# A change to a kernel

A Trainium2 kernel in raw Bass. Each change is traced through the code before it is run; then its result is given, and at the end why.

## The inputs

From the reference program:

~~~python
D_MODEL = 1024
BATCH = 1
SEQ = 256
DEPTH = 1
DEC_BATCH = 8
DEC_SEQ = 4
PAST_LEN = 2048
PAGE_SIZE = 128
GDN_HEADS = 8
GDN_DK = 128
GDN_DV = 128
GDN_CONV = 4
GDN_CHUNK = 64
QK_W = GDN_HEADS * GDN_DK
V_W = GDN_HEADS * GDN_DV
QKV_W = 2 * QK_W + V_W
CONF_DIM = D_MODEL
CONF_WIDTH = 31
MEM_LEN = 256
XA_HEADS = 4
XA_DH = D_MODEL // XA_HEADS
N_EXPERTS = 32
TOP_K = 4
D_FF = D_MODEL
SWIGLU_ALPHA = 1.702
SWIGLU_LIMIT = 7.0
SPLITS = (QKV_W, QKV_W + V_W, QKV_W + V_W + GDN_HEADS, QKV_W + V_W + 2 * GDN_HEADS,
          QKV_W + V_W + 2 * GDN_HEADS + 2 * CONF_DIM)
N_IN = SPLITS[-1] + 2 * D_MODEL
kernel_name = "hybrid_gdn_conformer_memxattn_moe_step"
~~~

The reference program's inputs, by name, type and shape:

~~~text
x_prompt: float32 [1, 256, 1024]
x_sample: float32 [8, 4, 1024]
mem_prompt: float32 [1, 256, 1024]
state_gdn: float32 [1, 8, 8, 128, 128]
state_gdn_conv: float32 [1, 8, 3, 3072]
state_conf_conv: float32 [1, 8, 30, 1024]
cache_mem_k: float32 [1, 8, 256, 4, 256]
cache_mem_v: float32 [1, 8, 256, 4, 256]
norm_mix: float32 [1, 1024]
w_in: float32 [1, 1024, 8208]
gdn_conv_w: float32 [1, 4, 3072]
gdn_a_log: float32 [1, 8]
gdn_dt_bias: float32 [1, 8]
gdn_norm: float32 [1, 128]
gdn_o: float32 [1, 1024, 1024]
conf_conv_w: float32 [1, 31, 1024]
conf_conv_b: float32 [1, 1024]
conf_ln_g: float32 [1, 1024]
conf_ln_b: float32 [1, 1024]
conf_pw2: float32 [1, 1024, 1024]
conf_pw2_b: float32 [1, 1024]
w_out: float32 [1, 1024, 1024]
norm_xa: float32 [1, 1024]
norm_mem: float32 [1, 1024]
xa_q: float32 [1, 1024, 1024]
xa_kv: float32 [1, 1024, 2048]
xa_o: float32 [1, 1024, 1024]
norm_ffn: float32 [1, 1024]
router_w: float32 [1, 1024, 32]
router_b: float32 [1, 32]
moe_w1: float32 [1, 32, 1024, 2048]
moe_b1: float32 [1, 32, 2048]
moe_w2: float32 [1, 32, 1024, 1024]
moe_b2: float32 [1, 32, 1024]
norm_final: float32 [1024]
~~~

## The kernel

This version passes the check below. Parts that the changes do not touch are left out, as marked.

~~~python
from contextlib import ExitStack
import concourse.bass as bass
from concourse import mybir
F32 = mybir.dt.float32
I32 = mybir.dt.int32
BF16 = mybir.dt.bfloat16
ALU = mybir.AluOpType
ACT = mybir.ActivationFunctionType
AX = mybir.AxisListType.X
P = 128
D = 1024
KC = D // P
SEQ, NB, DT = 256, 8, 4
NS = NB * DT
T = SEQ + NS
TT = (T + P - 1) // P
TROWS = [P, P, NS]
# ... lines 18 to 27 left out
E, TOPK = 32, 4
FC = D // P
CAP = 64
# ... lines 31 to 34 left out
def build(nc, d):
    with ExitStack() as ctx:
        def sb(name, shape, dt=F32):
            return ctx.enter_context(nc.sbuf_tensor(name, shape, dt))
        def sem(name):
            return ctx.enter_context(nc.semaphore(name))
        bank = [ctx.enter_context(nc.psum_tensor(f"bank{i}", [P, 512], F32)) for i in range(8)]
        ident = sb("ident", [P, P])
        ones = sb("ones", [P, P])
# ... lines 44 to 47 left out
        pick = sb("pick", [P, 4 * H - 1])
        slot_id = sb("slot_id", [P, CAP])
        slot_int = sb("slot_int", [P, CAP], I32)
# ... lines 51 to 53 left out
        rbias = sb("rbias", [P, E])
        w_ab = sb("w_ab", [P, KC, 2 * H])
        w_router = sb("w_router", [P, KC, E])
        ring = sb("ring", [P, RING, 2048])
        xT = sb("xT", [P, KC, T])
        hT = sb("hT", [P, KC, T])
        arena = sb("arena", [P, 19200])
        SC = sb("SC", [P, 3, T])
        sg = sb("sg", [P, 2, T])
        rounds = sb("rounds", [1, 2, E], I32)
        wide_rows = sb("wide_rows", [P, 2, TT * P])
        A_QKV, A_Z = 0, QC * GLEN
        A_CV = A_Z + KC * T
        A_SA = A_CV + KC * CLEN
        A_SB = A_SA + KC * T
        assert A_SB + KC * T <= 19200
        def at(off, *shape):
            n = 1
            for s in shape:
                n *= s
            v = arena[:, off:off + n]
            if len(shape) == 2:
                return v.rearrange("p (a b) -> p a b", a=shape[0])
            if len(shape) == 3:
                return v.rearrange("p (a b c) -> p a b c", a=shape[0], b=shape[1])
            return v
# ... lines 80 to 82 left out
        gate_a = at(A_SA, KC, T)
# ... lines 84 to 95 left out
        def vec(name, k):
            return prm[:, VEC[name] + k:VEC[name] + k + 1]
# ... lines 98 to 112 left out
        pieces, NP = [], {}
# ... lines 114 to 139 left out
        SLOT = [n % 5 if n < N_LATE else LATE[(n - N_LATE) % len(LATE)] for n in range(PRE)]
# ... lines 141 to 150 left out
        ld_x, ld_par, ld_conf, ld_gdn, ld_small = [sem(f"ld_{n}") for n in ("x", "par", "conf", "gdn", "small")]
        ld_mem, ld_state, masks_made, pads_made, tr_done, proj_done = [
            sem(n) for n in ["ld_mem", "ld_state", "masks_made", "pads_made", "tr_done", "proj_done"]]
        sq_made, sq_used, root_in, root_made, norm_made, act_self = [
            sem(n) for n in ["sq_made", "sq_used", "root_in", "root_made", "norm_made", "act_self"]]
        dve_self, pool_self, sig_made, acc_made, ab_done, ab_dve = [
            sem(n) for n in ["dve_self", "pool_self", "sig_made", "acc_made", "ab_done", "ab_dve"]]
# ... lines 158 to 162 left out
        stores, conf_tail_made, gdn_tail_made, taps_made, conf_made, conv_made = [
            sem(n) for n in ["stores", "conf_tail_made", "gdn_tail_made", "taps_made", "conf_made", "conv_made"]]
# ... lines 165 to 168 left out
        gc_read, unit_made, o_made, scores_done, max_made, exp_made = [
            sem(n) for n in ["gc_read", "unit_made", "o_made", "scores_done", "max_made", "exp_made"]]
        probs_made, pt_done, pt_made, xo_done, xo_made, s_scores = [
            sem(n) for n in ["probs_made", "pt_done", "pt_made", "xo_done", "xo_made", "s_scores"]]
        sT_unused, v_used, logits_done, chosen_made, counts_done, rounds_made = [
            sem(n) for n in ["sT_unused", "v_used", "logits_done", "chosen_made", "counts_done", "rounds_made"]]
        p_made, xg_done, xg_evac, gate_made, sigm_made, act_made = [
            sem(n) for n in ["p_made", "xg_done", "xg_evac", "gate_made", "sigm_made", "act_made"]]
        scat_done, scat_add, ex_self, ex_pe, ex_dve, ex_actv = [
            sem(n) for n in ["scat_done", "scat_add", "ex_self", "ex_pe", "ex_dve", "ex_actv"]]
        b1_made, which_made, hi_made, gates_made, gates_T_done, gates_T_made, b2_done = [
            sem(n) for n in ["b1_made", "which_made", "hi_made", "gates_made", "gates_T_done", "gates_T_made", "b2_done"]]
        hot_made, turned, hot_T_made, gate_slot_made, pick_made, act_turned, act_T_made, ld_b1 = [
            sem(n) for n in ["hot_made", "turned", "hot_T_made", "gate_slot_made", "pick_made", "act_turned",
                             "act_T_made", "ld_b1"]]
        b2_added, ld_b2, yhi_evac, ylo_made = [sem(n) for n in ["b2_added", "ld_b2", "yhi_evac", "ylo_made"]]
        scores_rows, decay_in, decay_exp, xt_start = [sem(n) for n in ["scores_rows", "decay_in", "decay_exp", "xt_start"]]
        rows_done, kv_turned, spread_made, decayed_states, st_prompt = [
            sem(n) for n in ["rows_done", "kv_turned", "spread_made", "decayed_states", "st_prompt"]]
# ... lines 188 to 193 stand in the diff
            n = {}
            def link(ins, signal=None, value=None, wait=True, lag=0):
                to = s if signal is None else signal
                n[to.name] = n.get(to.name, 0) + 1
                ins.then_inc(to, 1)
                if wait:
                    eng.wait_ge(to, n[to.name] - lag if value is None else value)
# ... lines 201 to 219 left out
        conf_rows = at(A_Z, D)
        gdn_rows = at(A_SA, QC * P)
        N_IN_JOBS = len(in_jobs)
# ... lines 223 to 229 stand in the diff
            if shape is None:
# ... lines 231 to 234 left out
        J_QKV, J_O, J_OUT, J_XQ, J_XO = 0, 24, 32, 40, 48
# ... lines 236 to 245 left out
        def job_ready(eng, j):
            eng.wait_ge(proj_done, j + 1)
        def job_left(eng, j):
            eng.wait_ge(proj_free[j % 4], j // 4 + 1)
        def proj_bank(j):
            return bank[j % 4][:, 0:T]
# ... lines 252 to 286 left out
        def half(off, *shape):
            n = 1
            for x in shape:
                n *= x
            v = arena[:, off:off + (n + 1) // 2].bitcast(BF16)[:, 0:n]
            if len(shape) == 2:
                return v.rearrange("p (a b) -> p a b", a=shape[0])
            return v
# ... lines 295 to 302 left out
        xq, xo = at(10240, KC, T), at(12544, KC, T)
# ... lines 304 to 307 left out
        xq_pad = at(2048, NB, KC, NS)
# ... lines 309 to 315 stand in the diff
        ex_off = at(3904, E)
        ex_place = at(3936, TT)
        ident_b, slot_pair = half(3940, P), at(4004, 2 * CAP)
        gates_hl = half(4132, TT * E, 2)
        hot_in, hot_out = half(4228, TT, CAP), half(4324, TT, 2 * CAP)
        gate_sel, gate_parts, gate_slot = half(4516, TT, 2), at(4520, 2), at(4522, 1)
        xg = at(4608, KC, CAP)
        gate_, lin_, sig_, act_ = [at(5120 + 512 * i, 512) for i in range(4)]
        act_T = at(7168, 4, P)
        y_hi, y_lo = half(7680, 512), half(7936, 512)
        hot_T = [half(8192 + 144 * i, T) for i in range(2)]
        pick_b1, which = half(8480, CAP), at(8512, E)
        ex_xg, ex_y, ex_cg = at(8544, KC, CAP), at(9056, 512), at(9568, T)
# ... lines 329 to 337 stand in the diff
            if n < SIG_GLU:
# ... lines 339 to 356 left out
        def flat3(ap):
            return ap.rearrange("p k n -> p (k n)")
# ... lines 359 to 374 left out
        tile_cols = [slice(0, P), slice(P, 2 * P), slice(2 * P, T)]
# ... lines 376 to 391 left out
        def _(pe):
            mm, tp = nc.tensor.matmul, nc.tensor.transpose
            tr = [0]
            def turn(srcs, rows=None, step_=None):
                n = tr[0]
                tr[0] += 1
                if n >= 2:
                    pe.wait_ge(tr_free[n % 2], n // 2)
                c = 0
                for src, r in srcs:
                    m_ = src.shape[1]
                    last = tp(bank[4 + n % 2][0:m_, c:c + r], src, ident[0:r, 0:r])
                    c += r
                last.then_inc(tr_done, 1)
            sq = [0]
            def sum_squares(b, n=KC, cols_=T, lag=0):
                for k in range(n):
                    pe.wait_ge(sq_made, sq[0] + 1)
                    mm(bank[b][:, 0:cols_], ones[:, :], SC[:, sq[0] % 2, 0:cols_],
                       start=(k == 0), stop=(k == n - 1)).then_inc(sq_used, 1)
# ... lines 412 to 421 stand in the diff
            def sum_square(k):
                pe.wait_ge(sq_made, sq[0] + 1)
# ... lines 424 to 440 stand in the diff
                START_AT[key] = mark[0]
# ... lines 442 to 715 left out
            project(J_O, "gdn_o", lambda k: qkv[:, 2 * H + k, 0:T])
            for key in JOB:
# ... lines 718 to 726 stand in the diff
                h, t = u // 2, u % 2
# ... lines 728 to 795 left out
            for c in range(XC):
# ... lines 797 to 813 stand in the diff
                for i in range(t):
                    mm(bank[7][0:r, E * t:E * (t + 1)], ones[:, 0:r], chosen[:, i, :], start=(i == 0), stop=False)
                mm(bank[7][0:r, E * t:E * (t + 1)], causal[0:r, 0, 0:r], chosen[0:r, t, :], start=(t == 0), stop=True)
            for t in range(TT):
# ... lines 818 to 839 stand in the diff
                                      start=(n == 0 and k == 0 and t == 0), stop=(n == 1 and k == KC - 1 and t == TT - 1),
                                      skip_group_check=True)
                last.then_inc(signal, 1)
# ... lines 843 to 877 left out
            def scatter(e, c):
                if c == 0:
                    pe.wait_ge(hot_T_made, e + 1)
                    pe.wait_ge(ylo_made, e + 1)
                if c >= 4:
                    pe.wait_ge(scat_add, e * 8 + (c - 3))
                out = bank[SCATTER[c % 4]][:, 0:T]
                f_ = slice(P * (c % 4), P * (c % 4 + 1))
                mm(out, y_hi[:, f_], hot_T[c // 4], start=True, stop=False)
                mm(out, y_lo[:, f_], hot_T[c // 4], start=False, stop=True).then_inc(scat_done, 1)
# ... lines 888 to 922 left out
            def expert(e, first, last_one):
                pe.wait_ge(xg_evac, e + 1)
                pe.wait_ge(pick_made, e + 1)
                hidden_bias()
                for k in range(KC):
                    hidden(e, k, xg).then_inc(w_free, 1)
# ... lines 929 to 948 stand in the diff
            with pe.Fori(2, E - 1) as e:
                extra(e, False)
# ... lines 951 to 963 stand in the diff
                before = [m for m in range(n) if SLOT[m] == SLOT[n]]
                if before:
                    sp.wait_ge(*piece_read(before[-1]))
                elif SLOT[n] in GDN_SLOTS:
                    sp.wait_ge(o_made, H)
                if n == 2:
                    sp.wait_ge(ld_par, 16 * 13)
                    sp.wait_ge(ld_gdn, 16)
                dst = ring[:, SLOT[n], :]
# ... lines 973 to 985 left out
            def first_ready(i):
                if w_slot(i) in MEM_SLOTS:
                    sp.wait_ge(stores, 48)
                    sp.wait_ge(xo_made, 2 * XH)
                else:
                    sp.wait_ge(*piece_read(LAST[w_slot(i)]))
# ... lines 992 to 997 stand in the diff
            own(pool.memset(ident[:, :], 0.0))
            own(pool.affine_select(out=ident[:, :], in_=ident[:, :], compare_op=ALU.not_equal, fill=1.0,
                                   base=0, pattern=[[-1, P]], channel_multiplier=1))
            own(pool.memset(ones[:, :], 1.0), masks_made)
            own(pool.memset(level_mask[:, :, :], 0.0))
            for l in range(LEVELS):
# ... lines 1004 to 1006 left out
                own(pool.affine_select(out=m, in_=m, compare_op=ALU.is_ge, fill=0.0, base=0,
                                       pattern=[[-2 * s, P // (2 * s)], [0, s]], channel_multiplier=1))
                own(pool.affine_select(out=m, in_=m, compare_op=ALU.is_ge, fill=0.0, base=s - 1,
                                       pattern=[[2 * s, P // (2 * s)], [0, s]], channel_multiplier=-1))
            own(pool.memset(causal[:, :, :], 0.0))
            own(pool.memset(causal[:, 0, :], 1.0))
            own(pool.affine_select(out=causal[:, 0, :], in_=causal[:, 0, :], compare_op=ALU.is_ge, fill=0.0,
                                   base=0, pattern=[[1, P]], channel_multiplier=-1))
# ... lines 1015 to 1017 left out
            own(pool.affine_select(out=batch_of[:, :], in_=batch_of[:, :], compare_op=ALU.is_ge, fill=0.0,
                                   base=0, pattern=[[-DT, NB]], channel_multiplier=1))
            own(pool.affine_select(out=batch_of[:, :], in_=batch_of[:, :], compare_op=ALU.is_ge, fill=0.0,
# ... lines 1021 to 1027 stand in the diff
            own(pool.memset(small[:, :], 0.0), masks_made)
            own(pool.memset(cvx[:, :, 0:CM], 0.0), pads_made)
            pool.wait_ge(tr_free[0], 3)
            pool.wait_ge(tr_free[1], 3)
# ... lines 1032 to 1065 left out
            states_out(H - 1)
# ... lines 1067 to 1076 stand in the diff
            for j in range(4):
# ... lines 1078 to 1091 stand in the diff
            V = nc.vector
            tt, ts, stt, cp = V.tensor_tensor, V.tensor_scalar, V.scalar_tensor_tensor, V.tensor_copy
            sq, root, norm = [0], [0], [0]
            def root_of(b, scale, eps, cols_=T):
                root[0] += 1
                ts(SC[:, 2, 0:cols_], b[:, 0:cols_], scale, eps, ALU.mult, ALU.add).then_inc(root_in, 1)
                dve.wait_ge(root_made, root[0])
                return V.reciprocal(SC[:, 2, 0:cols_], SC[:, 2, 0:cols_])
# ... lines 1100 to 1105 left out
            def rms(gain, b=6):
                sq[0] += KC
                dve.wait_ge(sq_used, sq[0])
                own(root_of(bank[b], 1.0 / D, 1e-6))
                normed(lambda k: xT[:, k, :], gain, lambda k: hT[:, k, :])
# ... lines 1111 to 1357 left out
            for n in range(H):
# ... lines 1359 to 1362 left out
                own(tt(qkv[:, m, 0:T], qkv[:, m, 0:T], zs[:, n, :], ALU.mult), o_made, wait=False)
            for c in range(KC):
                j = J_O + c
# ... lines 1366 to 1378 stand in the diff
                own(ts(stat[:, u:u + 1], stat[:, 32 + u:33 + u], -sc, None, ALU.mult), max_made)
            def divide(u, p_):
                dve.wait_ge(exp_made, u + 1)
# ... lines 1382 to 1389 stand in the diff
            def read_keys(b, i):
# ... lines 1391 to 1407 left out
            dve.wait_ge(s_scores, NB)
# ... lines 1409 to 1412 left out
            for b in range(NB):
# ... lines 1414 to 1495 stand in the diff
                link(ts(gate_, bank[1][:, :], 7.0, None, ALU.min), first_sig)
                link(ts(lin_, bank[2][:, :], 7.0, -7.0, ALU.min, ALU.max))
                link(stt(lin_, lin_, 1.0, gate_, ALU.add, ALU.mult))
# ... lines 1499 to 1540 left out
            def expert(e, first, last_one, at_):
# ... lines 1542 to 1549 left out
                        dve.wait_ge(s, v)
# ... lines 1551 to 1562 stand in the diff
                    dve.wait_ge(w_free, e * EPI + 1)
                    choose_bias(e + 1).then_inc(pick_made, 1)
# ... lines 1565 to 1568 left out
                if not last_one:
                    dve.wait_ge(xg_done, e + 2)
                    cp(flat3(xg), bank[0][:, 0:KC * CAP]).then_inc(xg_evac, 1)
                dve.wait_ge(hot_T_made, e + 1)
# ... lines 1573 to 1583 stand in the diff
            with dve.Fori(2, E - 1) as e:
# ... lines 1585 to 1587 left out
            expert(E - 1, False, True, (E - 1) * N_E)
# ... lines 1589 to 1599 stand in the diff
            A = nc.scalar.activation
            sq, root = [0], [0]
            def squares(src, n=KC, cols_=T):
                for k in range(n):
                    if sq[0] >= 2:
                        act.wait_ge(sq_used, sq[0] - 1)
                    A(SC[:, sq[0] % 2, 0:cols_], src(k), ACT.Square).then_inc(sq_made, 1)
                    sq[0] += 1
            def take_root(cols_=T):
                root[0] += 1
                act.wait_ge(root_in, root[0])
                A(SC[:, 2, 0:cols_], SC[:, 2, 0:cols_], ACT.Sqrt).then_inc(root_made, 1)
# ... lines 1612 to 1863 left out
            def squares_of_rows(job):
# ... lines 1865 to 1876 stand in the diff
                    act.wait_ge(max_made, u + 1)
                    if u >= 2:
                        act.wait_ge(pt_done, u - 1)
                    own(A(probs[:, u % 2, :], bank[u % 2][:, 0:ML], ACT.Exp, bias=stat[:, u:u + 1], scale=sc,
# ... lines 1881 to 1894 left out
            act.wait_ge(max_made, u + 1)
            own(A(probs[:, 0, :], bank[6][:, 0:ML], ACT.Exp, bias=stat[:, u:u + 1], scale=sc,
                  accum_out=stat[:, 16 + u:17 + u]), exp_made)
            act.dma_start(b2_rows, d["moe_b2"][0]).then_inc(ld_b2, 16)
            act.wait_ge(v_used, NB)
            A(xo_rows, bank[6][:, 0:ML], ACT.Copy).then_inc(xo_rows_made, 1)
# ... lines 1901 to 1912 stand in the diff
                n, r0 = load_rounds(act, e)
                with act.If(n > 0):
                    with act.Fori(0, n) as j:
                        r = act.snap(r0 + j)
                        act.wait_ge(ex_dve, r * XD + XDVE["gate"])
                        A(sig_, gate_, ACT.Sigmoid, scale=1.702).then_inc(ex_actv, 1)
# ... lines 1919 to 1936 left out
            act.wait_ge(which_made, 1)
# ... lines 1938 to 1942 left out
                expert(e, False, False)
# ... lines 1944 to 1961 stand in the diff
            act.wait_ge(st_prompt, 16 * H)
INS = ["x_prompt", "x_sample", "mem_prompt", "state_gdn", "state_gdn_conv", "state_conf_conv", "cache_mem_k",
       "cache_mem_v", "norm_mix", "w_in", "gdn_conv_w", "gdn_a_log", "gdn_dt_bias", "gdn_norm", "gdn_o",
       "conf_conv_w", "conf_conv_b", "conf_ln_g", "conf_ln_b", "conf_pw2", "conf_pw2_b", "w_out", "norm_xa",
# ... lines 1966 to 1984 left out
~~~

## The check

Each version is built for the chip and then run in the instruction-level simulator with its race detector on. The run must end, and the outputs must be finite and agree with the reference within bounds. A version can fail by a data race, a semaphore race, a deadlock, NaN or inf, wrong values, a read of memory that it has not written, or a refusal by the build. The simulator fills memory that was never written with NaN and refuses most reads of bytes that still belong to an earlier tile.

## Change 1, to the kernel above

~~~diff
--- before.py
+++ after.py
@@ -188,6 +188,8 @@
         tail_clear, pad_clear, xq_pad_made, xo_rows_made, xo_turned = [
             sem(n) for n in ["tail_clear", "pad_clear", "xq_pad_made", "xo_rows_made", "xo_turned"]]
         z_made, l2_done, l2_inv = [sem(n) for n in ["z_made", "l2_done", "l2_inv"]]
+        gained, mean_in, mean_root, inv_made, tok_turned, lo_made, y_turned, y_dve, y_act = [
+            sem(n) for n in ["gained", "mean_in", "mean_root", "inv_made", "tok_turned", "lo_made", "y_turned", "y_dve", "y_act"]]
         tr_free = [sem(f"tr_free{i}") for i in range(2)]
         proj_free = [sem(f"proj_free{i}") for i in range(4)]
         def chain(eng, s):
@@ -223,7 +225,6 @@
         N_GDN_JOBS = 6
         TR_KEYS = N_IN_JOBS
         TR_TOK = TR_KEYS + 4 * NB
-        TR_OUT = TR_TOK + 2 * TT
         assert TR_KEYS % 2 == 0
         def view(b, rows, n, shape):
             v = bank[b][0:rows, 0:n]
@@ -309,7 +310,12 @@
         pT_pad = at(4096, 2 * NB, XH * NS).rearrange("p (m b) n -> p m b n", m=2)
         xo_rows = at(6144, ML)
         tok_hi, tok_lo = half(0, TT, D), half(1536, TT, D)
-        logits, gates_, chosen, ties, run_a, run_b, place = [at(3072 + 96 * i, TT, E) for i in range(7)]
+        logits, gates_, chosen, place = [at(3072 + 96 * i, TT, E) for i in range(4)]
+        RPAD = E // 2
+        tie_pad, run_a, run_b = [at(6400 + TT * (RPAD + E) * i, TT, RPAD + E) for i in range(3)]
+        row_a, row_b = [at(6400 + TT * (RPAD + E) * 3 + (RPAD + E) * i, 1, RPAD + E)[0:1] for i in range(2)]
+        ties = tie_pad[:, :, RPAD:]
+        inv_norm = at(3772, 3)
         top = at(3744, TT, 8)
         need = at(3768, 3)
         rounds_f = at(3776, 4, E)[0:1]
@@ -329,9 +335,9 @@
         ex_onehot, ex_pg = half(9856, TT, 2 * CAP), at(10048, TT, 2 * CAP)
         b2_rows = at(10960, D)[0:E]
         gates_T = at(11984, T)[0:E]
-        b1_rows = half(12544, 2 * D)
-        b1_f, b1_r = at(13568, 2 * D)[0:3 * E], at(15616, 2 * D)[0:3 * E]
+        b1_f, b1_rows = at(14848, 2 * D)[0:3 * E], half(16896, 2 * D)
         SCATTER = (3, 4, 5, 7)
+        TOK_BANK = (4, 5, 0, 1, 2, 3)
         y_rows = at(0, TT, D)
         SIG_GLU, SIG_Z, SIG_LN = QC, QC + KC, QC + 2 * KC
         def sg_left(eng, n):
@@ -412,10 +418,12 @@
                     sq[0] += 1
             def piece(n):
                 pe.wait_ge(w_here[SLOT[n]], 16 * (USES[n] + 1))
-            def project_half(job, n, half, rhs):
+            def project_half(job, n, half, rhs, gained_from=None):
                 if job >= 4:
                     job_left(pe, job - 4)
                 for k in range(KC):
+                    if gained_from is not None:
+                        pe.wait_ge(gained, gained_from + k + 1)
                     last = mm(proj_bank(job), dense(n)[:, k, P * half:P * (half + 1)], rhs(k),
                               start=(k == 0), stop=(k == KC - 1))
                 last.then_inc(proj_done, 1)
@@ -424,17 +432,25 @@
                 mm(bank[6][:, 0:T], ones[:, :], SC[:, sq[0] % 2, 0:T],
                    start=(k == 0), stop=(k == KC - 1)).then_inc(sq_used, 1)
                 sq[0] += 1
-            def project(job, name, rhs, sums=False):
+            def project(job, name, rhs, after=None, gained_from=None):
                 for p_ in range(4):
                     piece(NP[name, p_])
                     for half in range(2):
                         n = 2 * p_ + half
-                        project_half(job + n, NP[name, p_], half, rhs)
-                        if sums and n >= 2:
-                            sum_square(n - 2)
-                if sums:
-                    sum_square(KC - 2)
-                    sum_square(KC - 1)
+                        project_half(job + n, NP[name, p_], half, rhs, gained_from if n == 0 else None)
+                        if after is not None:
+                            after(n)
+            def token_sum(k, start):
+                pe.wait_ge(sq_made, sq[0] + 1)
+                for t in range(TT):
+                    last = mm(bank[6][0:TROWS[t], E * TT + t:E * TT + t + 1], SC[:, sq[0] % 2, tile_cols[t]], ones[:, 0:1],
+                              start=start and t == 0, stop=(k == KC - 1), skip_group_check=True)
+                last.then_inc(sq_used, 1)
+                sq[0] += 1
+            def turn_rows(b, t, hf, signal):
+                for i in range(4):
+                    last = tp(bank[b][0:TROWS[t], P * i:P * (i + 1)], hT[:, 4 * hf + i, tile_cols[t]], ident[:, :])
+                last.then_inc(signal, 1)
             jobs, dones, mark = [0], [0], [0]
             def fill_begin(key):
                 JOB[key] = jobs[0]
@@ -718,9 +734,15 @@
                 if JOB[key] >= jobs[0] - 2:
                     fill_left(pe, key)
             job_left(pe, J_OUT - 4), job_left(pe, J_OUT - 3), job_left(pe, J_OUT - 2), job_left(pe, J_OUT - 1)
-            project(J_OUT, "w_out", lambda k: gate_a[:, k, :], sums=True)
-            pe.wait_ge(norm_made, 4)
-            project(J_XQ, "xa_q", lambda k: hT[:, k, :])
+            def sums_beside_out(n):
+                if n >= 2:
+                    sum_square(n - 2)
+            def sums_beside_xq(n):
+                if n == 0:
+                    sum_square(KC - 2)
+                    sum_square(KC - 1)
+            project(J_OUT, "w_out", lambda k: gate_a[:, k, :], sums_beside_out)
+            project(J_XQ, "xa_q", lambda k: hT[:, k, :], sums_beside_xq, 0)
             for j in range(J_XQ + 4, J_XQ + 8):
                 job_left(pe, j)
             def scores(u):
@@ -797,17 +819,25 @@
                 last = tp(bank[7][:, P * c:P * (c + 1)], xo_rows[:, P * c:P * (c + 1)], ident[:, :])
             last.then_inc(xo_turned, 1)
             pe.wait_ge(xo_made, NU + 1)
-            project(J_XO, "xa_o", lambda k: xo[:, k, :], sums=True)
-            pe.wait_ge(norm_made, 5)
+            pe.wait_ge(ld_small, 16 * 2)
+            def router_chunk(k):
+                pe.wait_ge(gained, KC + k + 1)
+                for t in range(TT):
+                    mm(bank[6][0:TROWS[t], E * t:E * (t + 1)], hT[:, k, tile_cols[t]], w_router[:, k, :],
+                       start=(k == 0 and t == 0), stop=(k == KC - 1), skip_group_check=True)
+                token_sum(k, False)
+            def beside_xo(n):
+                if n >= 2:
+                    router_chunk(n - 2)
+                if n == 6:
+                    turn_rows(4, 0, 0, tok_turned)
+                    turn_rows(5, 1, 0, tok_turned)
+            project(J_XO, "xa_o", lambda k: xo[:, k, :], beside_xo)
+            router_chunk(KC - 2)
+            router_chunk(KC - 1)
+            turn_rows(0, 2, 0, tok_turned)
             for t in range(TT):
-                for hf in range(2):
-                    turn([(hT[:, 4 * hf + i, tile_cols[t]], P) for i in range(4)])
-            pe.wait_ge(ld_small, 16 * 2)
-            for t in range(TT):
-                for k in range(KC):
-                    last = mm(bank[6][0:TROWS[t], E * t:E * (t + 1)], hT[:, k, tile_cols[t]], w_router[:, k, :],
-                              start=(k == 0), stop=(k == KC - 1))
-            last.then_inc(logits_done, 1)
+                turn_rows(1 + t, t, 1, tok_turned)
             pe.wait_ge(chosen_made, 1)
             for t in range(TT):
                 r = TROWS[t]
@@ -818,22 +848,24 @@
                 last = mm(bank[7][0:1, E * TT:E * (TT + 1)], ones[0:TROWS[t], 0:1], chosen[0:TROWS[t], t, :],
                           start=(t == 0), stop=(t == TT - 1))
             last.then_inc(counts_done, 1)
-            pe.wait_ge(gates_made, 1)
-            for t in range(TT):
-                last = tp(bank[0][0:E, P * t:P * t + TROWS[t]], gates_[0:TROWS[t], t, :], ident[0:TROWS[t], 0:TROWS[t]])
-            last.then_inc(gates_T_done, 1)
-            pe.wait_ge(tr_free[0], TR_OUT // 2)
-            pe.wait_ge(tr_free[1], TR_OUT // 2)
             def w_wait(e, i):
                 pe.wait_ge(w_here[w_slot(i)], e * 16 + w_count(i))
-            pe.wait_ge(gates_T_made, 1)
-            pe.wait_ge(ld_b2, 16)
-            for c in range(KC):
-                if c >= 2:
-                    pe.wait_ge(b2_added, c - 1)
-                mm(bank[4 + c % 2][:, 0:T], b2_rows[:, P * c:P * (c + 1)], gates_T, start=True, stop=True).then_inc(b2_done, 1)
-            def gather(hot, signal):
+            def turn_gates():
+                pe.wait_ge(gates_made, 1)
+                for t in range(TT):
+                    last = tp(bank[3][0:E, P * t:P * t + TROWS[t]], gates_[0:TROWS[t], t, :], ident[0:TROWS[t], 0:TROWS[t]])
+                last.then_inc(gates_T_done, 1)
+            def output_bias(c):
+                if c == 0:
+                    pe.wait_ge(gates_T_made, 1)
+                    pe.wait_ge(ld_b2, 16)
+                if c >= 4:
+                    pe.wait_ge(b2_added, c - 3)
+                mm(bank[SCATTER[c % 4]][:, 0:T], b2_rows[:, P * c:P * (c + 1)], gates_T, start=True, stop=True).then_inc(b2_done, 1)
+            def gather(hot, signal, first=False):
                 for n, part in enumerate((tok_hi, tok_lo)):
+                    if first:
+                        pe.wait_ge(lo_made if n else hi_made, 2 * TT)
                     for k in range(KC):
                         for t in range(TT):
                             last = mm(bank[0][:, CAP * k:CAP * (k + 1)], part[:, t, P * k:P * (k + 1)], hot[:, t, 0:CAP],
@@ -929,20 +961,26 @@
                     if not first and k in (2, 5):
                         for c in range(4):
                             scatter(e - 1, 4 * (k // 4) + c)
+                    if first and k == 1:
+                        turn_gates()
+                    if first and k in (3, 6):
+                        for c in range(4):
+                            output_bias(4 * (k // 4) + c)
                 if not last_one:
                     pe.wait_ge(p_made, e + 2)
                     gather(hot_in, xg_done)
+                if first:
+                    pe.wait_ge(b2_added, KC)
                 turn_hot(e)
                 pe.wait_ge(act_made, e + 1)
                 turn_act(act_turned)
                 pe.wait_ge(act_T_made, e + 1)
                 for i in range(4):
                     output(e, i, 6).then_inc(w_free, 1)
+            pe.wait_ge(p_made, 1)
+            gather(hot_in, xg_done, True)
+            pe.wait_ge(b1_made, 1)
             pe.wait_ge(rounds_made, 1)
-            pe.wait_ge(b2_added, KC)
-            pe.wait_ge(p_made, 1)
-            pe.wait_ge(b1_made, 1)
-            gather(hot_in, xg_done)
             for e in (0, 1):
                 extra(e, e == 0)
                 expert(e, e == 0, False)
@@ -951,13 +989,19 @@
                 expert(e, False, False)
             extra(E - 1, False)
             expert(E - 1, False, True)
-            for c in range(KC):
+            for c in range(4):
                 scatter(E - 1, c)
-            sum_squares(6)
-            pe.wait_ge(norm_made, 6)
+            for c in range(4):
+                scatter(E - 1, c + 4)
+                token_sum(c, c == 0)
+            pe.wait_ge(gained, 2 * KC + 4)
             for t in range(TT):
-                for half in range(2):
-                    turn([(hT[:, 4 * half + i, tile_cols[t]], P) for i in range(4)])
+                turn_rows(t, t, 0, y_turned)
+            for c in range(4, KC):
+                token_sum(c, False)
+            pe.wait_ge(gained, 3 * KC)
+            for t in range(TT):
+                turn_rows(3 + t, t, 1, y_turned)
         @block.sync
         def _(sp):
             for n, src in enumerate(pieces):
@@ -992,6 +1036,12 @@
             expert_in(0, first_ready)
             with sp.Fori(1, E) as e:
                 expert_in(e, lambda i: sp.wait_ge(w_free, e * EPI - EPI + (i + 1)))
+            sp.wait_ge(y_dve, 1)
+            sp.wait_ge(y_act, 1)
+            sp.dma_start(d["out_y_p"][0, 0:P], y_rows[:, 0, :]).then_inc(stores, 16)
+            sp.wait_ge(y_dve, 3)
+            sp.wait_ge(y_act, 3)
+            sp.dma_start(d["out_y_s"].rearrange("b s n -> (b s) n"), y_rows[0:NS, 2, :]).then_inc(stores, 16)
         @block.gpsimd
         def _(pool):
             own = chain(pool, pool_self)
@@ -1021,7 +1071,7 @@
                                    base=DT - 1, pattern=[[DT, NB]], channel_multiplier=-1))
             own(pool.memset(last_of[:, :], 0.0))
             own(pool.tensor_copy(last_of[:, DT - 1:NS:DT], batch_of[:, :]))
-            own(pool.iota(slot_int[:, :], pattern=[[1, CAP]], base=0, channel_multiplier=0))
+            own(pool.iota(slot_int[:, :], pattern=[[1, CAP]], base=1, channel_multiplier=0))
             own(pool.tensor_copy(slot_id[:, :], slot_int[:, :]))
             own(pool.memset(pick[:, :], 0.0))
             own(pool.memset(pick[:, 2 * H - 1:2 * H], 1.0))
@@ -1067,10 +1117,10 @@
             pool.wait_ge(proj_done, J_OUT)
             own(pool.memset(xq_pad, 0.0))
             own(pool.memset(pT_pad, 0.0), pad_clear)
-            pool.wait_ge(proj_done, J_XO + 8)
+            pool.wait_ge(s_scores, NB)
             for j in range(3):
                 pool.dma_start(b1_f[E * j:E * (j + 1), :], d["moe_b1"][0]).then_inc(ld_b1, 16)
-            own(pool.memset(b1_rows, 0.0))
+            own(pool.memset(b1_rows[3 * E:P, :], 0.0))
             own(pool.memset(hot_T[0], 0.0))
             own(pool.memset(hot_T[1], 0.0))
             own(pool.memset(which, 0.0))
@@ -1078,14 +1128,11 @@
                 own(pool.affine_select(out=which, in_=which, compare_op=ALU.not_equal, fill=1.0, base=-E * j,
                                        pattern=[[-1, E]], channel_multiplier=1), which_made if j == 3 else pool_self)
             pool.wait_ge(ld_b1, 48)
-            own(pool.tensor_copy(b1_rows[0:E, :], b1_f[0:E, :]))
-            for j in range(1, 3):
-                rows = slice(E * j, E * (j + 1))
-                own(pool.tensor_copy(b1_rows[rows, :], b1_f[rows, :]))
-                for i in range(j):
-                    own(pool.tensor_tensor(b1_r[rows, :], b1_f[rows, :] if i == 0 else b1_r[rows, :],
-                                           b1_rows[rows, :], ALU.subtract))
-                    own(pool.tensor_copy(b1_rows[rows, :], b1_r[rows, :]), b1_made if i == 1 else pool_self)
+            own(pool.tensor_copy(b1_rows[0:3 * E, :], b1_f))
+            for j in (2, 1):
+                rows = slice(0, E * j)
+                own(pool.tensor_tensor(b1_f[rows, :], b1_f[rows, :], b1_rows[rows, :], ALU.subtract))
+                own(pool.tensor_copy(b1_rows[rows, :], b1_f[rows, :]), b1_made if j == 1 else pool_self)
         @block.vector
         def _(dve):
             own = chain(dve, dve_self)
@@ -1366,13 +1413,25 @@
                 job_ready(dve, j)
                 own(tt(gate_a[:, c, :], proj_bank(j), gate_a[:, c, :], ALU.mult))
                 own(tt(gate_a[:, c, :], gate_a[:, c, :], gate_b[:, c, :], ALU.add), proj_free[j % 4], j // 4 + 1)
-            def residual(j0):
+            def residual(j0, gain):
                 for c in range(KC):
                     j = j0 + c
                     job_ready(dve, j)
                     own(tt(xT[:, c, :], xT[:, c, :], proj_bank(j), ALU.add), proj_free[j % 4], j // 4 + 1)
-            residual(J_OUT)
-            rms("norm_xa")
+                    own(ts(hT[:, c, :], xT[:, c, :], vec(gain, c), None, ALU.mult), gained, wait=False)
+            def token_norms(n):
+                own(ts(inv_norm[:, 0:2], bank[6][:, E * TT:E * TT + 2], 1.0 / D, 1e-6, ALU.mult, ALU.add))
+                own(ts(inv_norm[0:NS, 2:3], bank[6][0:NS, E * TT + 2:E * TT + 3], 1.0 / D, 1e-6, ALU.mult, ALU.add), mean_in)
+                dve.wait_ge(mean_root, n)
+                own(V.reciprocal(inv_norm, inv_norm), inv_made)
+            residual(J_OUT, "norm_xa")
+            sq[0] += KC
+            dve.wait_ge(sq_used, sq[0])
+            own(root_of(bank[6], 1.0 / D, 1e-6))
+            for c in range(KC):
+                j = J_XQ + c
+                job_ready(dve, j)
+                own(tt(xq[:, c, :], proj_bank(j), SC[:, 2, :], ALU.mult), proj_free[j % 4], j // 4 + 1)
             sc = XC ** -0.5 * P ** -0.5
             def row_max(u, b):
                 own(V.tensor_reduce(stat[:, 32 + u:33 + u], bank[b][:, 0:ML], AX, ALU.max))
@@ -1382,8 +1441,6 @@
                 own(V.reciprocal(stat[:, 16 + u:17 + u], stat[:, 16 + u:17 + u]))
                 own(ts(probs[:, p_, :], probs[:, p_, :], stat[:, 16 + u:17 + u], None, ALU.mult), probs_made)
             dve.wait_ge(pad_clear, 1)
-            for j in range(J_XQ + 4, J_XQ + 8):
-                job_left(dve, j)
             for b in range(NB):
                 last = cp(xq_pad[:, b, :, DT * b:DT * (b + 1)], xq[:, :, SEQ + DT * b:SEQ + DT * (b + 1)])
             own(last, xq_pad_made)
@@ -1414,82 +1471,80 @@
                 last = cp(pT_pad[:, :, b, :].rearrange("p m (h n) -> p m h n", h=XH)[:, :, :, DT * b:DT * (b + 1)],
                           bank[7][:, 0:2 * P].rearrange("p (m h n) -> p m h n", m=2, h=XH)[:, :, :, DT * b:DT * (b + 1)])
             own(last, pt_made)
-            residual(J_XO)
-            rms("norm_ffn")
-            own(V.memset(tok_hi[:, TT - 1, :], 0.0))
-            own(V.memset(tok_lo[:, TT - 1, :], 0.0), tail_clear)
-            for i in (0, 2, 4):
-                r = TROWS[i // 2]
-                dve.wait_ge(tr_done, TR_TOK + i + 1)
-                own(cp(tok_hi[0:r, i // 2, 0:512], bank[4 + i % 2][0:r, :]))
-                own(tt(tok_lo[0:r, i // 2, 0:512], bank[4 + i % 2][0:r, :], tok_hi[0:r, i // 2, 0:512], ALU.subtract),
-                    tr_free[0], (TR_TOK + i) // 2 + 1)
-                dve.wait_ge(hi_made, i // 2 + 1)
-                own(tt(tok_lo[0:r, i // 2, 512:D], bank[5][0:r, :], tok_hi[0:r, i // 2, 512:D], ALU.subtract),
-                    tr_free[1], (TR_TOK + i) // 2 + 1)
-            own(V.memset(logits, 0.0))
-            own(V.memset(gates_, 0.0))
-            own(V.memset(top, 0.0))
-            dve.wait_ge(logits_done, 1)
+            job_ready(dve, J_XO)
+            own(V.memset(tok_hi[:, TT - 1, :], 0.0), wait=False)
+            own(V.memset(tok_lo[:, TT - 1, :], 0.0), tail_clear, wait=False)
+            for zero in (logits, gates_, top, place, tie_pad, run_a, run_b, row_a, row_b):
+                own(V.memset(zero, 0.0), wait=False)
+            own(V.memset(inv_norm, 1.0), wait=False)
+            own(V.memset(ex_off, float(CAP)), wait=False)
+            own(cp(ident_b, ident[:, :]), wait=False)
+            own(cp(slot_pair.rearrange("p (i n) -> p i n", i=2), slot_id[:, :].unsqueeze(1).to_broadcast((P, 2, CAP))))
+            residual(J_XO, "norm_ffn")
+            sq[0] += KC
+            dve.wait_ge(sq_used, sq[0])
+            token_norms(1)
+            def token_low(g):
+                t, hf = g % TT, g // TT
+                r = TROWS[t]
+                f_ = slice(512 * hf, 512 * hf + 512)
+                dve.wait_ge(hi_made, g + 1)
+                own(stt(tok_lo[0:r, t, f_], bank[TOK_BANK[g]][0:r, :], inv_norm[0:r, t:t + 1], tok_hi[0:r, t, f_],
+                        ALU.mult, ALU.subtract), lo_made, wait=False)
             for t in range(TT):
                 r = TROWS[t]
-                own(tt(logits[0:r, t, :], bank[6][0:r, E * t:E * (t + 1)], rbias[0:r, :], ALU.add))
-                own(V.max(top[0:r, t, :], logits[0:r, t, :]))
+                own(stt(logits[0:r, t, :], bank[6][0:r, E * t:E * (t + 1)], inv_norm[0:r, t:t + 1], rbias[0:r, :],
+                        ALU.mult, ALU.add), wait=(t == TT - 1))
+            for t in range(TT):
+                r = TROWS[t]
+                own(V.max(top[0:r, t, :], logits[0:r, t, :]), wait=(t == TT - 1))
             fourth = top[:, :, TOPK - 1:TOPK].to_broadcast((P, TT, E))
             first_ = top[:, :, 0:1].to_broadcast((P, TT, E))
+            own(tt(ties, logits, fourth, ALU.is_equal), wait=False)
             own(tt(chosen, logits, fourth, ALU.is_gt))
-            own(tt(run_a, logits, fourth, ALU.is_equal))
-            own(cp(ties, run_a))
-            own(V.tensor_reduce(need, chosen, AX, ALU.add))
+            def running(a, b, c):
+                for n in range(RPAD.bit_length()):
+                    s = 1 << n
+                    own(tt(b[:, :, RPAD:], a[:, :, RPAD:], a[:, :, RPAD - s:RPAD + E - s], ALU.add))
+                    a, b, c = b, c, b
+                return a[:, :, RPAD:]
+            own(V.tensor_reduce(need, chosen, AX, ALU.add), wait=False)
+            run = running(tie_pad, run_a, run_b)
             own(ts(need, need, -1.0, float(TOPK), ALU.mult, ALU.add))
-            def running(a, b, n, rows):
-                s = 1
-                while s < n:
-                    own(cp(b[rows, :, 0:s], a[rows, :, 0:s]))
-                    own(tt(b[rows, :, s:n], a[rows, :, s:n], a[rows, :, 0:n - s], ALU.add))
-                    a, b = b, a
-                    s *= 2
-                return a
-            run = running(run_a, run_b, E, slice(0, P))
             own(tt(run, run, need.unsqueeze(2).to_broadcast((P, TT, E)), ALU.is_le))
             own(tt(run, run, ties, ALU.mult))
             own(tt(chosen, chosen, run, ALU.add), chosen_made)
-            own(tt(gates_, logits, first_, ALU.subtract), max_made)
+            for g in range(3):
+                token_low(g)
+            dve.wait_ge(counts_done, 1)
+            own(tt(place[:, 0:2, :].rearrange("p t e -> p (t e)"), bank[7][:, 0:2 * E],
+                   chosen[:, 0:2, :].rearrange("p t e -> p (t e)"), ALU.mult), wait=False)
+            own(tt(place[0:NS, 2, :], bank[7][0:NS, 2 * E:3 * E], chosen[0:NS, 2, :], ALU.mult))
+            def one_hot(dst, slots, e, n):
+                return tt(dst, slots[:, 0:n].unsqueeze(1).to_broadcast((P, TT, n)),
+                          place[:, :, bass.ds(e, 1)].to_broadcast((P, TT, n)), ALU.is_equal)
+            own(one_hot(hot_in, slot_id, 0, CAP), p_made)
+            for g in range(3, 2 * TT):
+                token_low(g)
+            cnt = bank[7][0:1, E * TT:E * (TT + 1)]
+            extra_n = row_a[:, 0, RPAD:]
+            own(ts(extra_n, cnt, float(CAP), None, ALU.is_gt))
+            for j in range(2, (T - 1) // CAP + 1):
+                own(stt(extra_n, cnt, float(CAP * j), extra_n, ALU.is_gt, ALU.add))
+            own(cp(rounds_f[:, 0, :], extra_n), wait=False)
+            own(cp(rounds[:, 0, :], extra_n), wait=False)
+            r_ = running(row_a, row_b, row_a)
+            own(tt(rounds[:, 1, :], r_[:, 0, :], rounds_f[:, 0, :], ALU.subtract), rounds_made)
+            own(tt(gates_, logits, first_, ALU.subtract), max_made, wait=False)
+            dve.wait_ge(which_made, 1)
+            own(cp(pick_b1, which[:, 0:1].to_broadcast((P, CAP))), pick_made, wait=False)
+            dve.wait_ge(xg_done, 1)
+            own(cp(flat3(xg), bank[0][:, 0:KC * CAP]), xg_evac, wait=False)
             dve.wait_ge(exp_made, NU + 2)
             own(tt(gates_, gates_, chosen, ALU.mult))
             own(V.tensor_reduce(need, gates_, AX, ALU.add))
             own(V.reciprocal(need, need))
             own(tt(gates_, gates_, need.unsqueeze(2).to_broadcast((P, TT, E)), ALU.mult), gates_made)
-            dve.wait_ge(gates_T_done, 1)
-            own(cp(gates_T, bank[0][0:E, 0:T]), gates_T_made)
-            own(V.memset(place, -1.0))
-            own(V.memset(ex_off, float(CAP)))
-            dve.wait_ge(stores, 48)
-            own(cp(ident_b, ident[:, :]))
-            own(cp(slot_pair.rearrange("p (i n) -> p i n", i=2), slot_id[:, :].unsqueeze(1).to_broadcast((P, 2, CAP))))
-            g_flat = gates_.rearrange("p t e -> p (t e)")
-            own(cp(gates_hl[:, :, 0], g_flat))
-            own(tt(gates_hl[:, :, 1], g_flat, gates_hl[:, :, 0], ALU.subtract))
-            dve.wait_ge(counts_done, 1)
-            for t in range(TT):
-                r = TROWS[t]
-                own(tt(place[0:r, t, :], bank[7][0:r, E * t:E * (t + 1)], chosen[0:r, t, :], ALU.mult))
-                own(ts(place[0:r, t, :], place[0:r, t, :], -1.0, None, ALU.add))
-            cnt = bank[7][0:1, E * TT:E * (TT + 1)]
-            own(ts(rounds_f[:, 0, :], cnt, float(CAP), None, ALU.is_gt))
-            for j in range(2, (T - 1) // CAP + 1):
-                own(stt(rounds_f[:, 0, :], cnt, float(CAP * j), rounds_f[:, 0, :], ALU.is_gt, ALU.add))
-            own(cp(rounds_f[:, 1, :], rounds_f[:, 0, :]))
-            r_ = running(rounds_f[:, 1:2, :], rounds_f[:, 2:3, :], E, slice(0, 1))
-            own(tt(rounds_f[:, 3:4, :], r_, rounds_f[:, 0:1, :], ALU.subtract))
-            own(cp(rounds[:, 0, :], rounds_f[:, 0, :]))
-            own(cp(rounds[:, 1, :], rounds_f[:, 3, :]), rounds_made)
-            for c in range(KC):
-                dve.wait_ge(b2_done, c + 1)
-                own(tt(xT[:, c, :], xT[:, c, :], bank[4 + c % 2][:, 0:T], ALU.add), b2_added)
-            def one_hot(dst, slots, e, n):
-                return tt(dst, slots[:, 0:n].unsqueeze(1).to_broadcast((P, TT, n)),
-                          place[:, :, bass.ds(e, 1)].to_broadcast((P, TT, n)), ALU.is_equal)
             def choose_bias(e):
                 return cp(pick_b1, which[:, bass.ds(e, 1)].to_broadcast((P, CAP)))
             def swiglu(link, first_sig, sig_wait, last_sig):
@@ -1551,12 +1606,22 @@
                 if not first:
                     y_low(e)
                     dve.wait_ge(turned, e)
+                if first:
+                    dve.wait_ge(gates_T_done, 1)
+                    own(cp(gates_T, bank[3][0:E, 0:T]), gates_T_made)
+                    g_flat = gates_.rearrange("p t e -> p (t e)")
+                    own(cp(gates_hl[:, :, 0], g_flat))
+                    own(tt(gates_hl[:, :, 1], g_flat, gates_hl[:, :, 0], ALU.subtract))
                 one_hot(hot_out, slot_pair, e, 2 * CAP)
                 cp(gate_sel, gates_hl.rearrange("p (t e) i -> p t e i", e=E)[:, :, bass.ds(e, 1), :]
                    .rearrange("p t o i -> p t (o i)")).then_inc(hot_made, 1)
                 if not first:
                     for c in range(KC):
                         add_in(e, c)
+                if first:
+                    for c in range(KC):
+                        dve.wait_ge(b2_done, c + 1)
+                        own(tt(xT[:, c, :], xT[:, c, :], bank[SCATTER[c % 4]][:, 0:T], ALU.add), b2_added, wait=False)
                 if not last_one:
                     dve.wait_ge(xg_done, e + 1)
                     one_hot(hot_in, slot_id, e + 1, CAP).then_inc(p_made, 1)
@@ -1573,11 +1638,6 @@
                 link(tt(gate_slot, gate_parts[:, 0:1], gate_parts[:, 1:2], ALU.add), gate_slot_made, e + 1)
                 assert n[0] == N_E, n[0]
             N_E = 2
-            dve.wait_ge(which_made, 1)
-            own(choose_bias(0), pick_made)
-            own(one_hot(hot_in, slot_id, 0, CAP), p_made)
-            dve.wait_ge(xg_done, 1)
-            own(cp(flat3(xg), bank[0][:, 0:KC * CAP]), xg_evac)
             for e in (0, 1):
                 extra(e, e == 0)
                 expert(e, e == 0, False, e * N_E)
@@ -1589,11 +1649,15 @@
             y_low(E)
             for c in range(KC):
                 add_in(E, c)
-            rms("norm_final")
-            for i in (0, 2, 4):
-                r = TROWS[i // 2]
-                dve.wait_ge(tr_done, TR_OUT + i + 1)
-                own(cp(y_rows[0:r, i // 2, 0:512], bank[4 + i % 2][0:r, :]), tr_free[0], (TR_OUT + i) // 2 + 1)
+                dve.wait_ge(scat_add, 8 * E - KC + c + 1)
+                own(ts(hT[:, c, :], xT[:, c, :], vec("norm_final", c), None, ALU.mult), gained, wait=False)
+            sq[0] += KC
+            dve.wait_ge(sq_used, sq[0])
+            token_norms(2)
+            for t in range(TT):
+                r = TROWS[t]
+                dve.wait_ge(y_turned, t + 1)
+                own(ts(y_rows[0:r, t, 0:512], bank[t][0:r, :], inv_norm[0:r, t:t + 1], None, ALU.mult), y_dve, wait=False)
         @block.scalar
         def _(act):
             own = chain(act, act_self)
@@ -1865,12 +1929,14 @@
                 for k in range(KC):
                     job_left(act, job + k)
                     squares(lambda _: xT[:, k, :], 1)
-                take_root()
+            def token_root(n):
+                act.wait_ge(mean_in, n)
+                A(inv_norm, inv_norm, ACT.Sqrt).then_inc(mean_root, 1)
+            def table(f):
+                A(pick[:, 0:1], ones[:, 0:1], f)
             squares_of_rows(J_OUT)
-            for c in range(KC):
-                j = J_XQ + c
-                job_ready(act, j)
-                A(xq[:, c, :], proj_bank(j), ACT.Copy).then_inc(proj_free[j % 4], 1)
+            take_root()
+            table(ACT.Exp)
             sc = XC ** -0.5 * P ** -0.5
             for u in range(2 * XH + 1):
                 if u < 2 * XH:
@@ -1901,12 +1967,18 @@
             act.wait_ge(xo_turned, 1)
             A(xo[:, :, SEQ:T].rearrange("p (h c) n -> p h c n", c=XC),
               bank[7][:, 0:ML].rearrange("p (c h n) -> p h c n", c=XC, h=XH), ACT.Copy).then_inc(xo_made, 1)
+            table(ACT.Sqrt)
             squares_of_rows(J_XO)
+            token_root(1)
+            table(ACT.Exp)
             act.wait_ge(tail_clear, 1)
-            for i in (1, 3, 5):
-                r = TROWS[i // 2]
-                act.wait_ge(tr_done, TR_TOK + i + 1)
-                own(A(tok_hi[0:r, i // 2, 512:1024], bank[4 + i % 2][0:r, :], ACT.Copy), hi_made)
+            act.wait_ge(inv_made, 1)
+            for g in range(2 * TT):
+                t, hf = g % TT, g // TT
+                r = TROWS[t]
+                act.wait_ge(tok_turned, g + 1)
+                own(A(tok_hi[0:r, t, 512 * hf:512 * hf + 512], bank[TOK_BANK[g]][0:r, :], ACT.Copy, scale=inv_norm[0:r, t:t + 1]),
+                    hi_made, wait=False)
             act.wait_ge(max_made, 2 * XH + 2)
             own(A(gates_, gates_, ACT.Exp), exp_made)
             def extra(e, first):
@@ -1944,18 +2016,21 @@
             extra(E - 1, False)
             expert(E - 1, False, True)
             results(E)
-            act.wait_ge(scat_add, 8 * E)
-            squares(lambda k: xT[:, k, :])
-            take_root()
-            for i in (1, 3, 5):
-                r = TROWS[i // 2]
-                act.wait_ge(tr_done, TR_OUT + i + 1)
-                A(y_rows[0:r, i // 2, 512:1024], bank[4 + i % 2][0:r, :], ACT.Copy).then_inc(tr_free[1], 1)
-            act.wait_ge(tr_free[0], TR_OUT // 2 + TT)
-            act.wait_ge(tr_free[1], TR_OUT // 2 + TT)
-            act.dma_start(d["out_y_p"][0].rearrange("(t p) n -> p t n", p=P), y_rows[:, 0:2, :]).then_inc(stores, 16)
-            act.dma_start(d["out_y_s"].rearrange("b s n -> (b s) n"), y_rows[0:NS, 2, :]).then_inc(stores, 16)
-            act.wait_ge(stores, 16 * 5)
+            table(ACT.Sqrt)
+            for k in range(KC):
+                act.wait_ge(scat_add, 8 * E - KC + k + 1)
+                squares(lambda _: xT[:, k, :], 1)
+            token_root(2)
+            act.wait_ge(inv_made, 2)
+            for t in range(TT):
+                r = TROWS[t]
+                act.wait_ge(y_turned, TT + t + 1)
+                A(y_rows[0:r, t, 512:D], bank[3 + t][0:r, :], ACT.Copy, scale=inv_norm[0:r, t:t + 1]).then_inc(y_act, 1)
+                if t == 1:
+                    act.wait_ge(y_dve, 2)
+                    act.wait_ge(y_act, 2)
+                    act.dma_start(d["out_y_p"][0, P:SEQ], y_rows[:, 1, :]).then_inc(stores, 16)
+            act.wait_ge(stores, 16 * 6)
             act.wait_ge(st_conf_rows, 16 * (1 + NB))
             act.wait_ge(st_gdn_rows, 32)
             act.wait_ge(st_out, 16 * H)
~~~

### Trace

1. Inventory, in diff order.
- Nine semaphores are added: `gained`, `mean_in`, `mean_root`, `inv_made`, `tok_turned`, `lo_made`, `y_turned`, `y_dve`, `y_act`.
- `TR_OUT` goes. The arena layout gains padded scan buffers at 6400, `inv_norm` at 3772, `b1_f` at 14848 and `b1_rows` at 16896.
- PE: `project` takes hooks. `token_sum` writes bank 6 columns 96 to 98, and `turn_rows` uses banks 4, 5, 0, 1, 2, 3. The router overlaps `J_XO`. Gate transpose and output bias move into expert 0 on banks 3, 4, 5, 7. The tail is rebuilt.
- SP stores two of the three y tiles.
- Pool: `slot_id` starts at 1, the b1 work starts at `s_scores`, and the split is rewritten.
- DVE: `residual` writes unnormalised `hT` and `token_norms` is new. Routing is reordered, `wait_ge(stores, 48)` goes, and gates, bias and tail move.
- ACT: `table` writes `pick[:, 0:1]`, `token_root` is new, copies are scaled, and the final wait is 16*6.

2. Arena overlaps. `need` is 3768..3770, `inv_norm` 3772..3774, and `rounds_f` starts at 3776. `place` is 3360..3455. Each padded buffer is 3*48=144 words: 6400, 6544, 6688, then `row_a` 6832 and `row_b` 6880, ending at 6928. `xo_rows` ends at 6400. `sig_` (6144..6656) and `act_` (6656..7168) overlap the scans. Can expert 0 overwrite them early? The rows are last used before `rounds_made`, and `gate_` comes later on the same DVE queue, with ACT waiting on it. Closed.

3. `xo` ends at 12544+2304=14848, exactly where `b1_f` begins. `b1_f` ends at 16896, where `b1_rows` takes 1024 words to 17920. PE reads `gate_a` only for `J_OUT`, long before the score matmuls that signal `s_scores`. `hot_T` at 8192 and `which` at 8512 are also cleared earlier than before; lines naming some of the arena's tenants are left out, and nothing printed shows a clash.

4. Scan. `RPAD=16`, and `bit_length()` is 5, so s=1,2,4,8,16. At s=16 the slice is 0..32, inside the padded buffer. Buffers: tie_pad to run_a, run_a to run_b, then alternating; `ties` survives. Pads are zeroed, and the slot-pair copy waits on `dve_self` afterwards. The row scan goes row_a, row_b, row_a; the exclusive result subtracts `rounds_f[:, 0]`, saved first. Correct.

5. Slot base. `place` is the inclusive rank times `chosen`: 1, 2, ... for chosen tokens, 0 otherwise, and slots are 1..64. An unchosen 0 matches nothing. The rows past `NS` in tile 2 stay 0 from the memset. With `ex_off` at 64 both sides of an extra round shift by one. Consistent.

6. b1 split. Rows 0..95 receive bf16(b). For j=2, rows 0..63 hold b-hi and its rounding mid. For j=1, rows 0..31 subtract mid and round. Rows 64+e, 32+e and e therefore hold hi, mid and lo, and `which` sums them. Rows 96..127 are zeroed. `b1_made` fires only at j=1, and each `own` waits between Pool instructions.

7. `J_OUT` into `J_XQ`. DVE writes `hT[c]` and increments `gained` to c+1; PE job 40 waits for 1..8. Job 44 needs job 40 freed, which needs `root_of`, which needs eight more `sq_used`. Is that a cycle? `sums_beside_xq(0)` issues squares 6 and 7 right after job 40, so none. DVE then frees job 40 through `xq = bank * SC[2]`. Normalisation commutes with the projection because it scales token columns. PE waits for 44..47 before scores.

8. Bank 6 router. The first matmul at k=0, t=0 has start and 128 output rows, so by the Trainium skill's PSUM page it clears the bank's bits in all four quadrants. Columns 32..95 and 96..98 then overwrite at k=0 and accumulate from k=1. The final `sq_used` is on the last matmul of chunk 7, and the page on TensorE states that matmuls complete in order; DVE reads afterwards. Earlier bank-6 readers are covered by `xo_rows_made`.

9. Token transposes. At n=6 banks 4 and 5 are rewritten without a `tr_free` wait. Could key evacuation still be reading? `router_chunk(4)` has waited for `gained` 13 (DVE, after its key reads) and for ACT's J_XO square, issued after ACT's attention work. Closed for both queues. Banks 0..3 follow `gained` 16, after the DVE add for job 55. `TOK_BANK` matches the six turns.

10. Gather writes bank 0 after waiting only `hi_made` 6 for the high part. Does `token_low(2)` still read bank 0? It precedes the `p_made` instruction on DVE, and PE waits for `p_made` 1. The low part waits `lo_made` 6, covering banks 1, 2, 3.

11. Expert 0. `turn_gates` at k=1 uses bank 3, free since `lo_made` 6. Bias c=0..3 uses banks 3, 4, 5, 7 after `gates_T_made`; c=4 waits `b2_added` 1. DVE copies gates, makes `hot_out`, then adds eight biases, then sets `p_made`; PE waits for `p_made` 2 only after all hidden chunks. No cycle. `turn_hot` follows `b2_added` 8. `gates_hl` is now first written after `extra(0)`; the extra body is left out, so whether it reads that buffer is undecided, while `gates_` itself is complete.

12. `table` writes `pick` column 0. PE's GDN reads precede `J_OUT`, whose release ACT has waited for. The three later writes are separated by waits depending on later ACT completions. `inv_norm` is memset, so Sqrt over all three columns reads finite bytes.

13. Tail. `scat_add` targets 8E-8+c+1 match `add_in(E, c)`. `token_sum(0)` restarts bank 6 after `ylo_made` and after ACT's results. Banks 0..2 turn at `gained` 20; banks 3..5 at 24, after every scatter add. ACT waits for `y_turned` 4, 5, 6. SP stores tiles 0 and 2, ACT tile 1, each after both halves. `stores` totals 3+3=6, matching 16*6.

14. The removed DVE wait on `stores` 48 stood ahead of the writes to 3940..4228. Pool already cleared 2048..6144 before it, so no live store source lay there. SP keeps its own wait for the ring.

15. Weighing. No printed fault emerges. The riskiest new access is PE's rewrite of banks 4 and 5 without `tr_free`, closed by `gained` and `sq_made` in `router_chunk`. Residual doubt sits in the hidden extra body and the earlier Pool clears. The forecast is a pass.

Verdict before the run: it passes the check (chance of passing: 77 in 100).

### Result

The version passed the check. It also gave the right result on a Trainium2 chip.

## Why change 1 passed

A near version was refused by the build:

~~~text
AssertionError: ran out of SBUF while allocating tensor wide_rows (dt.float32[128, 2, 384]); need 3072B, have 3068B (base=226276, top=229344)
  line 2058, in kernel: build(nc, d)
  line 65, in build: wide_rows = sb("wide_rows", [P, 2, TT * P])
  line 38, in sb: return ctx.enter_context(nc.sbuf_tensor(name, shape, dt))
~~~

From that version to this one:

~~~diff
--- before.py
+++ after.py
@@ -62,5 +62,4 @@
         sg = sb("sg", [P, 2, T])
         rounds = sb("rounds", [1, 2, E], I32)
-        table_in = sb("table_in", [P, 1])
         wide_rows = sb("wide_rows", [P, 2, TT * P])
         A_QKV, A_Z = 0, QC * GLEN
@@ -1508,5 +1507,5 @@
                     s = 1 << n
                     own(tt(b[:, :, RPAD:], a[:, :, RPAD:], a[:, :, RPAD - s:RPAD + E - s], ALU.add))
-                    a, b, c = b, (c if n == 0 else a), None
+                    a, b, c = b, c, b
                 return a[:, :, RPAD:]
             own(V.tensor_reduce(need, chosen, AX, ALU.add), wait=False)
@@ -1935,5 +1934,5 @@
                 A(inv_norm, inv_norm, ACT.Sqrt).then_inc(mean_root, 1)
             def table(f):
-                A(table_in[:, :], ones[:, 0:1], f)
+                A(pick[:, 0:1], ones[:, 0:1], f)
             squares_of_rows(J_OUT)
             take_root()
~~~

The easiest break was four bytes of SBUF. In the near version `table_in = sb("table_in", [P, 1])` stands just before `wide_rows`. One F32 per partition is 4 B, and the message gives base 226276 and top 229344, so 3068 B remained for a tensor of 2*384*4 = 3072 B. Without that line the base is 226272 and `wide_rows` fits with zero bytes left. The deciding limit is the message's `top`. The skill's SBUF page gives 224 KiB active but about 208 KiB usable; this allocator's top of 229344 is an address just below 224 KiB, not a size, so the two need not differ.

Change 1 adds no `sb(...)` tensor. Its new buffers are views of the unchanged 19200-word arena, and `table(f)` writes `pick[:, 0:1]`, which already exists. That reuse destroys a mask column, so it needs the readers of `pick` to be done. ACT reaches `table(ACT.Exp)` only after `squares_of_rows(J_OUT)` and `take_root()`, which follow the `w_out` projection. The lines that read `pick` are left out; the passing run shows no conflict.

The rotation `a, b, c = b, c, b` gives the same buffer sequence as the old expression, so it has no bearing on the refusal.

The trace in hindsight. Step 12 came nearest: it saw that `table` writes `pick` column 0 and argued that the readers were finished. No step asked why no new tensor was used or weighed the SBUF total, so the zero-byte margin went unnoticed. Steps 4, 8, 9, 11 and 13 recount correctly: scan shifts 1 to 16, `gained` 13, 16, 20 and 24, `b2_added` 1, and `stores` 16*6. Steps 3, 11 and 12 rested on left-out lines for the `hot_T` region, the `extra` body and the `pick` readers. The check's pass and the correct chip result settle those doubts for this input.

To carry over. When a change needs a throwaway operand in a kernel whose last SBUF tensor fits exactly, count even a [P, 1] allocation in bytes; if it reuses a live buffer instead, check that all readers of the overwritten column are finished.
